# A change to a kernel

A Trainium2 kernel in Tile. Each change is traced through the code before it is run; then its result is given, and at the end why.

## The inputs

From the reference program:

~~~python
D_MODEL = 2048
BATCH = 1
SEQ = 512
DEPTH = 1
D_MIX = D_MODEL
D_CONV = D_MIX // 2
CONV_WIDTH = 3
N_HEADS = 8
HEAD_DIM = 128
D_ATTN = N_HEADS * HEAD_DIM
N_KV_HEADS = 2
GQA_GROUP = N_HEADS // N_KV_HEADS
D_KV = N_KV_HEADS * HEAD_DIM
N_BRANCH = 3
CMP_LEN = 32
CMP_STRIDE = 16
CMP_HIDDEN = 256
SLC_LEN = 64
N_SLC = 16
WINDOW = 512
Q_BLOCK = 128
ROPE_THETA = 10000.0
D_FF = 4 * D_MODEL
EPS = 1e-6
FORCE_BONUS = 1e4
D_IN = 3 * D_CONV + D_ATTN + 2 * N_BRANCH * D_KV + N_BRANCH * N_HEADS
kernel_name = "hybrid_shortconv_nsa_adaln_block"
_drawn_inputs = setup_inputs
def setup_inputs(seed: int = 0) -> dict:
    key = jax.random.key(seed)
    ks = jax.random.split(key, 24)
    f32 = jnp.float32
    def nrm(k, shape, s):
        return jax.random.normal(k, shape, f32) * s
    L = DEPTH
    return {
        "x": nrm(ks[0], (BATCH, SEQ, D_MODEL), 1.0),
        "c": nrm(ks[1], (BATCH, D_MODEL), 1.0),
        "w_ada": nrm(ks[2], (L, D_MODEL, 6 * D_MODEL), 0.5 * D_MODEL ** -0.5),
        "b_ada": nrm(ks[3], (L, 6 * D_MODEL), 0.02),
        "norm1_g": 1.0 + nrm(ks[4], (L, D_MODEL), 0.02),
        "w_in": nrm(ks[5], (L, D_MODEL, D_IN), D_MODEL ** -0.5),
        "conv_w": nrm(ks[6], (L, CONV_WIDTH, D_CONV), CONV_WIDTH ** -0.5),
        "conv_b": nrm(ks[7], (L, D_CONV), 0.02),
        "cmp_pe_k": nrm(ks[8], (L, CMP_LEN, HEAD_DIM), 0.1),
        "cmp_pe_v": nrm(ks[9], (L, CMP_LEN, HEAD_DIM), 0.1),
        "cmp_w1_k": nrm(ks[10], (L, CMP_LEN * HEAD_DIM, CMP_HIDDEN), (CMP_LEN * HEAD_DIM) ** -0.5),
        "cmp_w2_k": nrm(ks[11], (L, CMP_HIDDEN, HEAD_DIM), CMP_HIDDEN ** -0.5),
        "cmp_w1_v": nrm(ks[12], (L, CMP_LEN * HEAD_DIM, CMP_HIDDEN), (CMP_LEN * HEAD_DIM) ** -0.5),
        "cmp_w2_v": nrm(ks[13], (L, CMP_HIDDEN, HEAD_DIM), CMP_HIDDEN ** -0.5),
        "gnorm_conv_g": 1.0 + nrm(ks[14], (L, D_CONV), 0.02),
        "gnorm_attn_g": 1.0 + nrm(ks[15], (L, D_ATTN), 0.02),
        "w_out": nrm(ks[16], (L, D_MIX, D_MODEL), D_MIX ** -0.5),
        "norm2_g": 1.0 + nrm(ks[17], (L, D_MODEL), 0.02),
        "w_ff1": nrm(ks[18], (L, D_MODEL, D_FF), D_MODEL ** -0.5),
        "w_ff2": nrm(ks[19], (L, D_FF, D_MODEL), D_FF ** -0.5),
        "normf_g": 1.0 + nrm(ks[20], (D_MODEL,), 0.02),
    }
def setup_inputs(seed=0):
    import zlib
    import numpy as np
    out = dict(_drawn_inputs(seed))
    spreads = {}
    factors = {'norm1_g': 7.133,
     'conv_b': 191.53,
     'cmp_pe_k': 8.0,
     'cmp_pe_v': 13.234,
     'gnorm_conv_g': 112.316,
     'gnorm_attn_g': 109.901,
     'norm2_g': 18.091,
     'normf_g': 24.011}
    for name, (base, spread) in spreads.items():
        noise = np.random.default_rng([zlib.crc32(name.encode()), seed]).standard_normal(out[name].shape)
        drawn = base * np.exp(spread * noise) if base else spread * noise
        out[name] = __import__('jax').numpy.asarray(drawn.astype(out[name].dtype))
    for name, factor in factors.items():
        out[name] = (out[name] * factor).astype(out[name].dtype)
    return out
~~~

## The kernel

This version passes the check below. Parts that the changes do not touch are left out, as marked.

~~~python
import math
from itertools import cycle
from contextlib import ExitStack
import concourse.bass as bass
import concourse.tile as tile
from concourse import mybir
from concourse._compat import with_exitstack
F32 = mybir.dt.float32
F32R = mybir.dt.float32r
BF16 = mybir.dt.bfloat16
AF = mybir.ActivationFunctionType
OP = mybir.AluOpType
AX = mybir.AxisListType
P = 128
T = 512
D = 2048
NK = D // P
HD = 128
NG = 2
NR = 4
NQ = T // P
NCMP = (T - 32) // 16 + 1
EPS = 1e-6
NEG = -1e30
SCALE = HD ** -0.5
BLOB = 1072
SLOT = 1024
NMAIN = 29
NSIDE = 7
NWA = 8
NBANK = 6
NLATE = 14
NATT = 3
NGATE = 6
NWARM = 3
SLACK = 4.0
MARGIN = 6.0
FAST = 378e3
V_BADA, V_N1, V_CW, V_CB, V_GC, V_GA, V_N2, V_C, V_ID, V_END = \
    0, 96, 112, 136, 144, 152, 160, 176, 192, 320
C_COS, C_SIN, C_MASK, C_CMASK, C_ROW, C_END = 0, 512, 1024, 1152, 1280, 1281
M_SH1, M_SC1, M_G1, M_SH2, M_SC2, M_G2 = range(6)
W_A, W_F, W_V, W_T = 64, 128, 134, 256
def weave(ap, m):
    names = " ".join("xyz"[:len(ap.shape) - 2])
    return ap.rearrange(f"p {names} (a b i) -> p {names} a i b", b=2, i=m)
def plainly(ap, m):
    names = " ".join("xyz"[:len(ap.shape) - 2])
    return ap.rearrange(f"p {names} (a i b) -> p {names} a i b", b=2, i=m)
def by_block(ap, pattern="p (r b i) -> p r i b"):
    return ap.rearrange(pattern, b=2, i=W_A)
class Order:
    RATE = 340e3
# ... lines 54 to 56 left out
    def __init__(self, tc, tag, count, passes=1):
        self.tc, self.tag, self.count, self.passes = tc, tag, count, passes
        self.lane, self.kept, self.slack, self.table = 0, set(), 0.0, 0
        self.margin = 0.0
        self.column = 0.000441
        self.due, self.waits, self.lead = None, False, 0.0
        self.nodes, self.past, self.seen, self.rings = [], {}, {}, {}
        self.outer, self.loose = set(), False
        for e in ("tensor", "vector", "scalar", "sync", "gpsimd"):
            setattr(self, e, Order.Engine(self, e, getattr(tc.nc, e)))
    class Engine:
        def __init__(self, order, name, real):
            self.order, self.name, self.real = order, name, real
        def __getattr__(self, op):
            def record(*args, **kw):
                self.order.record(self.name, op, getattr(self.real, op), args, kw)
            return record
    @staticmethod
    def extent(ap):
        pat = list(ap.ap)
        if ap.space == bass.MemoryType.DRAM:
            return ap.name, ap.offset, ap.offset + sum((n - 1) * abs(s) for s, n in pat)
        if ap.space == bass.MemoryType.PSUM:
            return ap.name, 0, T
        lo = ap.offset % pat[0][0] if pat[0][0] else ap.offset
        return ap.name, lo, lo + sum((n - 1) * abs(s) for s, n in pat[1:])
    @staticmethod
    def width(ap):
        n = 1
        for _, c in list(ap.ap)[1:]:
            n *= c
        return n
# ... lines 89 to 123 left out
        read = {ap.name for ap in ins}
# ... lines 125 to 159 left out
    def keep(self, tile):
        self.kept.add(tile.name)
    def emit(self):
        nodes = self.nodes
        t, ideal, fixed, best = 0.0, {}, None, None
        for x in nodes:
            if x.eng == "tensor" and not x.loose:
                ideal[x.i] = t
                t += x.cost
            for i in x.preds:
                nodes[i].succs.append(x.i)
        for n in range(self.passes):
            total, out = self.plan(ideal, t, fixed)
            if best is None or total < best[0]:
                best = total, [(x.begin, x.i) for x in out]
            ideal = {x.i: x.begin for x in nodes if x.eng == "tensor" and not x.loose}
            t = total
            fixed = sorted(ideal, key=lambda i: (ideal[i], i)) if n % 2 == 0 else None
        self.total = best[0], sum(x.cost for x in nodes if x.eng == "tensor"), t
        for begin, i in best[1]:
            nodes[i].begin = begin
        prev = None
        for _, i in sorted(best[1]):
            ins = self.tc.keep_in_program_order(nodes[i].call())
            if nodes[i].born:
                if prev is not None:
                    self.tc.add_manual_dep(
                        ins.ins, prev.ins.name,
                        mybir.DependencyInfo(mybir.DependencyClass.NoSync, mybir.DependencyReason.DATA),
                        reason="slot order")
                prev = ins
# ... lines 191 to 277 left out
def hybrid_layer(ctx: ExitStack, tc: tile.TileContext, a, out):
    nc = tc.nc
    PSUM = bass.MemoryType.PSUM
    consts = ctx.enter_context(tc.tile_pool(name="consts", bufs=1))
    small = ctx.enter_context(tc.tile_pool(name="small", bufs=4))
    mainp = ctx.enter_context(tc.tile_pool(name="mainp", bufs=NMAIN))
    dram = ctx.enter_context(tc.tile_pool(name="dram", bufs=1, space=bass.MemoryType.DRAM))
    front = ExitStack()
    attc = front.enter_context(tc.tile_pool(name="attc", bufs=1))
    stage = front.enter_context(tc.tile_pool(name="stage", bufs=2))
    def slot(dtype=F32, name="m"):
        return mainp.tile([P, SLOT], dtype, name=name, tag="m")
    def pair(dtype=F32, name="m"):
        return slot(dtype, name)[:, :2 * T].rearrange("p (a b) -> p a b", a=2)
# ... lines 292 to 295 left out
    ts = [small.tile([P, T], F32, name="t", tag="t", bufs=5) for _ in range(5)]
    scr, temps = ts[0].bitcast(BF16), cycle(ts[1:])
    accums = cycle([small.tile([P, T], F32, name="sacc", tag="acc2k", bufs=2) for _ in range(2)])
    wraw = cycle([stage.tile([P, BLOB + 16], F32, name="raw", bufs=3) for _ in range(3)])
    whl = cycle([[stage.tile([P, BLOB + 16], F32R, name=n) for n in ("wh", "wl")] for _ in range(2)])
    accs = cycle([small.tile([P, 2], F32, name="acc") for _ in range(4)])
    def temp(shape=(P, T), dtype=F32, name=None):
        t = next(temps)[:, :math.prod(shape[1:])].bitcast(dtype)
        if len(shape) == 4:
            return t.rearrange("p (a b c) -> p a b c", b=shape[2], c=shape[3])
        return t if len(shape) == 2 else t.rearrange("p (a b) -> p a b", b=shape[2])
    def accum(name=None):
        return next(accums)
    class lane:
        def __init__(self, n):
            self.n = n
        def __enter__(self):
            self.n, order.lane = order.lane, self.n
        def __exit__(self, *_):
            order.lane = self.n
    class floating:
        def __enter__(self):
            order.loose = True
        def __exit__(self, *_):
            order.loose = False
    def weights(src, cols=1024, spare=False):
        raw = next(wraw)[:, :cols]
        nc.sync.dma_start(out=raw, in_=src)
        wh, wl = (slot(F32R, name="sw") for _ in range(2)) if spare else next(whl)
        wh, wl = wh[:, :cols], wl[:, :cols]
        nc.scalar.activation(wh, raw, AF.Copy)
        nc.vector.tensor_tensor(out=wl, in0=raw, in1=wh.bitcast(F32), op=OP.subtract)
        return wh, wl
    def split(dst, src):
        nc.scalar.activation(dst[:, 0], src, AF.Copy)
        nc.vector.tensor_tensor(out=dst[:, 1], in0=src, in1=dst[:, 0].bitcast(F32), op=OP.subtract)
    def mm3_low(ps, lh, ll, rh, rl, start, stop):
        nc.tensor.matmul(ps, lh, rl, start=start, stop=False)
        nc.tensor.matmul(ps, lh, rh, start=False, stop=False)
        nc.tensor.matmul(ps, ll, rh, start=False, stop=stop)
    def mm3(ps, lh, ll, rh, rl, start, stop, more=False, m=0):
        if m:
            ps, rh, rl = plainly(ps, m), weave(rh, m), weave(rl, m)
        nc.tensor.matmul(ps, lh, rh, start=start, stop=False, skip_group_check=more)
        nc.tensor.matmul(ps, lh, rl, start=False, stop=False, skip_group_check=more)
        nc.tensor.matmul(ps, ll, rh, start=False, stop=stop, skip_group_check=more)
    vec = consts.tile([P, V_END], F32, name="vec")
# ... lines 343 to 350 left out
    attc_cst = attc.tile([P, 320], F32, name="cst")
# ... lines 352 to 357 left out
    ones = consts.tile([P, P], F32, name="ones")
    nc.vector.memset(ones, 1.0)
    eps = consts.tile([P, 1], F32, name="eps")
    nc.vector.memset(eps, EPS)
    mod = consts.tile([P, 96], F32, name="mod")
    aff = consts.tile([P, 2 * NK], F32, name="aff")
    cs = [pair(name="cs") for _ in range(2)]
    sc = small.tile([P, NK], F32, name="sc", bufs=1)
# ... lines 366 to 370 left out
    nc.scalar.activation(small.tile([P, 1], F32, name="junk", bufs=1), th[:, 0:1], AF.Sqrt, scale=0.0, bias=eps)
# ... lines 372 to 375 left out
    def dot(w, i, acc, n, c=None, t=None):
        nc.vector.tensor_tensor_reduce(out=scr if t is None else t, in0=w,
                                       in1=(cs if c is None else c)[i].rearrange("p a b -> p (a b)"), scale=1.0,
                                       scalar=acc[:, 0:1] if i else vec[:, V_BADA + n:V_BADA + n + 1],
                                       op0=OP.mult, op1=OP.add,
                                       accum_out=mod[:, n:n + 1] if i else acc[:, 0:1])
    def ada_steps(n):
        acc = next(accs)
        for i in range(2):
            w = ring[turn[0] % (4 if 0 in part_done else NWA)]
            turn[0] += 1
            order.slack = 0.0 if n // NK in (M_SC1, M_SH1) else SLACK
            nc.sync.dma_start(out=w, in_=a["w_ada"][2 * n + i])
            order.slack = 0.0
            dot(w, i, acc, n)
            yield 1.25
    def col(which, k):
        return mod[:, which * NK + k:which * NK + k + 1]
    def row_norm(bank, square, width, dst, t0=0, t1=NQ):
        total = bank()
        for t in range(t0, t1):
            nc.tensor.matmul(total[:, t:t + 1], square[:, t * P:(t + 1) * P], ones[:, 0:1],
                             start=True, stop=True)
        return row_bcast(bank, total[:, t0:t1], width, dst[:, t0 * P:t1 * P])
    def row_bcast(bank, total, width, dst):
        n = total.shape[-1]
        rs = small.tile([P, NQ], F32, name="rs", bufs=3)[:, :n]
        nc.scalar.activation(rs, total, AF.Sqrt, scale=1.0 / width, bias=eps)
        nc.vector.reciprocal(rs, rs)
        ps = spread(bank, rs)
        if dst is not None:
            nc.scalar.activation(dst, ps[:, :n * P], AF.Copy)
        return ps
    def spread(bank, v):
        ps = bank()
        for n in range(v.shape[-1]):
            nc.tensor.matmul(ps[:, n * P:(n + 1) * P], v[:, n:n + 1].to_broadcast([P, P]), ident,
                             start=True, stop=True)
        return ps
    def modulate(x, k, which, sh):
        t = temp(name="tmod")[:, :x.shape[-1]]
        nc.scalar.activation(t, x, AF.Identity, scale=aff[:, which * NK + k:which * NK + k + 1],
                                 bias=col(sh, k))
        return t
    def scale_col(which, k, sc, g):
        nc.vector.scalar_tensor_tensor(out=aff[:, which * NK + k:which * NK + k + 1], in0=col(sc, k),
                                           scalar=1.0, in1=vec[:, g + k:g + k + 1], op0=OP.add, op1=OP.mult)
    proj = ExitStack()
    side = proj.enter_context(tc.tile_pool(name="side", bufs=NSIDE, reuse_waits="tile"))
    psp = proj.enter_context(tc.tile_pool(name="psp", bufs=8, space=PSUM))
    banks = cycle([psp.tile([P, T], F32, name="ps") for _ in range(8)])
    def bank():
        return next(banks)
# ... lines 429 to 431 left out
    def busy(x):
        nc.tensor.matmul(idle[:, :x.shape[-1]], ident, x, start=True, stop=True)
# ... lines 434 to 458 left out
    csd = [dram.tile([P, 2, T], F32, name=f"csd{i}") for i in range(2)]
# ... lines 460 to 465 left out
    def tokens(k, r):
        x = xs[k // 2][:, k % 2]
        if k < 3:
            nc.vector.scalar_tensor_tensor(out=x, in0=r, scalar=aff[:, k:k + 1], in1=x, op0=OP.mult, op1=OP.mult)
            h = side.tile([P, 2, T], F32R, name="h")
            nc.scalar.activation(h[:, 0], x, AF.Identity, bias=col(M_SH1, k))
            return h, x, col(M_SH1, k)
        nc.vector.tensor_tensor(out=x, in0=x, in1=r, op=OP.mult)
        h = side.tile([P, 2, T], F32R, name="h") if k < NSIDE else pair(F32R, name="h_m")
        t = modulate(x, k, 0, M_SH1)
        nc.scalar.activation(h[:, 0], t, AF.Copy)
        return h, t
    def low(h, t, sh=None):
        if sh is None:
            nc.vector.tensor_tensor(out=h[:, 1], in0=t, in1=h[:, 0].bitcast(F32), op=OP.subtract)
        else:
            nc.vector.scalar_tensor_tensor(out=h[:, 1], in0=t, scalar=sh, in1=h[:, 0].bitcast(F32), op0=OP.add,
                                               op1=OP.subtract)
        hs.append(h)
    def rope(dst, ps, turned=False):
# ... lines 486 to 497 left out
        yield 0.65
    def rope_split(dst, ps, scale):
        t = temp(name="rs2")
        yield from rope(t, ps, True)
        nc.scalar.activation(dst[:, 0], t, AF.Copy, scale=scale)
        yield 0.0
        nc.vector.scalar_tensor_tensor(out=dst[:, 1], in0=t, scalar=scale, in1=dst[:, 0].bitcast(F32),
                                           op0=OP.mult, op1=OP.subtract)
        yield 0.65
    kc, kwin = [], []
    kslc = [attc.tile([P, 2, 32 + T], F32R, name=f"kslc{g}") for g in range(NG)]
    def keys():
        kk = pair(name="kc")
        kc.extend(kk[:, g] for g in range(NG))
        for g in range(NG):
            yield from rope(kc[g], part[0, g])
        for g in range(NG):
            kwin.append(pair(F32R, name="kwin"))
            pairs = [rope_split(kslc[g][:, :, 32:], part[0, 4 + g], 1.0),
                     rope_split(kwin[g], part[0, 6 + g], 1.0)]
            for a_, b_ in zip(*pairs):
                yield a_ + b_
# ... lines 520 to 540 left out
    def blob(s):
        return weights(a[steps[s][0]][steps[s][1]])
# ... lines 543 to 545 left out
    rs = row_bcast(bank, total.rearrange("p (t c) -> p t c", c=P)[:, :, 0], D, None)
# ... lines 547 to 549 left out
    nc.scalar.activation(small.tile([P, 1], F32, name="junk", bufs=1), eps, AF.Tanh)
# ... lines 551 to 618 left out
    def other():
        return next(others)
# ... lines 621 to 633 left out
    def more_ada(n):
        for _ in range(min(n, len(todo))):
            m, acc = todo.pop(0), next(accs)
            for i in range(2):
                w = ring[turn[0] % 4]
                turn[0] += 1
                order.slack = SLACK
                nc.sync.dma_start(out=w, in_=a["w_ada"][2 * m + i])
                order.slack = 0.0
                dot(w, i, acc, m)
# ... lines 644 to 646 left out
    def tick():
        if background:
            try:
                with lane(-1):
                    next(background[0])
            except StopIteration:
                background.pop(0)
    def project(src, tiles):
        ps = bank()
        for half in range(2):
            wh, wl = ahead.pop() if ahead else weights(src(half))
            for j in range(8):
                k = half * 8 + j
                s = slice(j * P, (j + 1) * P)
                mm3(ps, wh[:, s], wl[:, s], tiles[k][:, 0], tiles[k][:, 1], k == 0, k == NK - 1, m=W_A)
            tick()
            more_ada(1)
        return ps
    vcmp = attc.tile([P, NG, 2, P], F32R, name="vcmp")
# ... lines 666 to 668 left out
    attc.tile([P, 56], F32, name="fill")
# ... lines 670 to 713 left out
        nc.scalar.activation(tt, tt, AF.Tanh, scale=math.sqrt(2.0 / math.pi))
# ... lines 715 to 760 left out
        nc.scalar.activation(z, v, AF.Identity, scale=cw[2], bias=vec[:, V_CB + j:V_CB + j + 1])
# ... lines 762 to 775 left out
    gates = attc.tile([P, NQ, NG, NR, 3], F32, name="gates")
    vv, vps = {}, []
    def gate(g, t):
        return gates[:, t, g].rearrange("p r b -> p (r b)")
    def open_gate(g, t):
        nc.vector.tensor_scalar(gate(g, t), gate(g, t), 1.0, 0.5, op0=OP.add, op1=OP.mult)
    def hold(g, t, src):
        if t % 2 == 0:
            vps.append(pair(F32R, name="vv").rearrange("p h (t c) -> p h t c", t=2))
        vv[g, t] = vps[-1][:, :, t % 2]
        split(vv[g, t], src[:, :256])
    def values(g):
        pv = [both[i] for i in (4, 6, 7, 5)] if g else [bank() for _ in range(NQ)]
        for n, blk in enumerate(range(4) if g == 0 else (2, 3, 1, 0)):
# ... lines 790 to 799 left out
            if g == 0 and blk == 1:
                with floating():
                    row_norm(other, sacc, 1024, rc)
                    nc.scalar.activation(small.tile([P, 1], F32, name="junk", bufs=1), rc[:, 0:1], AF.Tanh)
# ... lines 804 to 815 left out
    def head(n):
        q = pair(F32R, name="q")
        for _ in rope_split(q, raws[n], SCALE):
            pass
        qs.append(q)
    def mixed(j):
        y = ys[j // 2][:, j % 2]
        nc.vector.scalar_tensor_tensor(out=y, in0=y, scalar=vec[:, V_GC + j:V_GC + j + 1], in1=rc,
                                       op0=OP.mult, op1=OP.mult)
        m = pair(F32R, name="mix")
        split(m, y)
        mix.append(m)
    def heads(g):
        for n in range(g * NR, g * NR + NR):
            head(n)
            yield
    def between():
        yield from heads(0)
        for j in range(8):
            mixed(j)
            if j % 2:
                yield
# ... lines 838 to 871 left out
    pa = att.enter_context(tc.tile_pool(name="pa", bufs=8, reuse_waits="tile"))
    pss = att.enter_context(tc.tile_pool(name="pss", bufs=3, space=PSUM, reuse_waits="tile"))
    psw = att.enter_context(tc.tile_pool(name="psw", bufs=2, space=PSUM, reuse_waits="tile"))
    psv = att.enter_context(tc.tile_pool(name="psv", bufs=1, space=PSUM, reuse_waits="tile"))
    pst = att.enter_context(tc.tile_pool(name="pst", bufs=2, space=PSUM, reuse_waits="tile"))
    ssq = attc.tile([P, NG, NQ], F32, name="ssq")
# ... lines 878 to 884 left out
    pws = cycle([psw.tile([P, T], F32, name="pw") for _ in range(2)])
    scores = cycle([pss.tile([P, T], F32, name="s") for _ in range(3)])
    turned = cycle([pst.tile([P, T], F32, name="pt") for _ in range(2)])
    pvs = cycle([psv.tile([P, T], F32, name="pv")])
    ps_ = cycle([pa.tile([P, T], F32, name="p") for _ in range(8)])
    tts = cycle([pa.tile([P, 2, T], F32R, name="tt", bufs=3) for _ in range(3)])
    pcs = cycle([attc.tile([P, NR + 3, 32], F32, name="pc", bufs=2) for _ in range(2)])
    srs = cycle([attc.tile([P, P], F32, name="sr")])
    cols4 = {n: cycle([small.tile([P, NR], F32, name=n) for _ in range(4)]) for n in ("nm", "sm", "cf")}
# ... lines 894 to 909 left out
    def attention(g, qb):
        L = (qb + 1) * P
# ... lines 912 to 986 left out
        for n, (_, v) in enumerate(jobs):
# ... lines 988 to 1018 left out
    tot = small.tile([P, NQ], F32, name="tot", bufs=1)
# ... lines 1020 to 1043 left out
    ffp = ffn.enter_context(tc.tile_pool(name="ffp", bufs=2, reuse_waits="tile"))
    psf = ffn.enter_context(tc.tile_pool(name="psf", bufs=8, space=PSUM, reuse_waits="tile"))
    HT = T // 2
    rw = cycle([ffp.tile([P, 1024], F32, name="rw", bufs=6) for _ in range(6)])
    ffp.tile([P, 48], F32, name="skip", bufs=1)
    gt = cycle([ffp.tile([P, 2, 2, HT], F32R, name="gt", bufs=3) for _ in range(3)])
    raw12 = cycle([ffp.tile([P, 1024], F32, name="gt", bufs=3) for _ in range(3)])
    gb = cycle([ffp.tile([P, 2, HT], F32R, name="gb", bufs=1)])
    p1s = cycle([ffp.tile([P, HT], F32, name="p1", bufs=3) for _ in range(3)])
    sg = {t: cycle([ffp.tile([P, 1024], d, name="sg", bufs=2) for _ in range(2)])
          for t, d in (("first", F32R), ("sums", F32))}
    hl = cycle([ffp.tile([P, n], F32R, name=f"hl{n}", bufs=b) for n, b in ((2176, 2), (2128, 1))
                for _ in range(b)])
    banks = cycle([psf.tile([P, T], F32, name="pf") for _ in range(8)])
    LO, HI = slice(0, HT), slice(HT, T)
    halves = (LO, HI)
    whole = slice(0, T)
    def bankf():
        return next(banks)
    def raw_blob(src):
        raw = next(rw)
        nc.sync.dma_start(out=raw, in_=src)
        return raw
    def hl_tile(lo=0):
        t = next(hl)
        return t[:, lo:lo + 1024], t[:, lo + 1024:lo + 2048]
    def hl_split():
        t = next(hl)
        return [bass.AP(tensor=t.tensor, offset=t.offset + o, ap=[t.ap[0], [528, 2], [1, 512]]) for o in (0, 1088)]
    def columns(w, k):
        return w[:, k * P:(k + 1) * P] if len(w.shape) == 2 else w[:, k // 4, k % 4 * P:(k % 4 + 1) * P]
    def hilo(dst, src, minus=False):
        if len(dst[0].shape) == 3:
            src = src.rearrange("p (a b) -> p a b", a=2)
        if minus:
            nc.scalar.activation(dst[0], src, AF.Copy, scale=-1.0)
            nc.vector.scalar_tensor_tensor(out=dst[1], in0=src, scalar=-1.0, in1=dst[0].bitcast(F32),
                                           op0=OP.mult, op1=OP.subtract)
        else:
            nc.scalar.activation(dst[0], src, AF.Copy)
            nc.vector.tensor_tensor(out=dst[1], in0=src, in1=dst[0].bitcast(F32), op=OP.subtract)
        return dst
    def square_into(sacc, xm, c, first):
        def like(v):
            return v if len(xm.shape) == 2 else v.rearrange("p (c t) -> p c t", c=2)
        if first:
            nc.scalar.activation(like(sacc[:, c]), xm, AF.Square)
        else:
            sq = temp(name="sq")[:, c]
            nc.scalar.activation(like(sq), xm, AF.Square)
            nc.vector.tensor_tensor(out=sacc[:, c], in0=sacc[:, c], in1=sq, op=OP.add)
    def residual(ps, m, c):
        xm = x1[m // 4 * 2 + m % 2][:, :, m // 2 % 2]
        if c == whole:
            ps = ps.rearrange("p (c t) -> p c t", c=2)
        else:
            xm = xm[:, int(c != LO)]
        nc.vector.scalar_tensor_tensor(out=xm, in0=ps, scalar=col(M_G1, m), in1=xm,
                                       op0=OP.mult, op1=OP.add)
        square_into(sacc, xm, c, m == 0)
    late_ada(len(behind), 4, nc.sync)
    x1d = [dram.tile([P, 2, 2, HT], F32, name=f"x1d{i}") for i in range(NK // 2)]
    sacc = accum()
# ... lines 1107 to 1118 left out
    for i in range(8):
# ... lines 1120 to 1123 left out
        elif i == 4:
            dst = [next(gt).rearrange("p a b c -> p (a b c)")
                   for _ in range(2)]
        else:
            dst = [slot(F32R, name="kw")[:, :1024] for _ in range(2)]
        kept.append(hilo(dst, raw_blob(a["w_oa2"][i])))
    def late_out(hf):
# ... lines 1131 to 1138 left out
        for i in range(8):
            c = halves[hf]
            residual(ps[i // 2][:, halves[i % 2]], 8 + i, c)
            if i % 4 > 1:
                j = 4 + i // 4 * 2 + i % 2
                nc.gpsimd.dma_start(out=x1d[j][:, hf], in_=x1[j][:, hf])
    B1, U6, T5, B2, T7, B3, T4, G12 = range(8)
    r2 = accum("rc")
    tok = [[None] * 4 for _ in range(7)]
    def tslot():
        return slot(F32R, name="tk")[:, :4 * HT].rearrange("p (k h t) -> p k h t", k=2, h=2)
    def tsplit(dst, src):
        nc.scalar.activation(dst[:, :, 0], src, AF.Copy)
        nc.vector.tensor_tensor(out=dst[:, :, 1], in0=src, in1=dst[:, :, 0].bitcast(F32), op=OP.subtract)
    def sub(dst, x, y, op=OP.subtract):
        nc.vector.tensor_tensor(out=dst, in0=x, in1=y, op=op)
    def normed(i, hf):
        c = halves[hf]
        x = x1[i][:, hf]
        t = temp((P, 2, HT), name="xr")
        nc.vector.tensor_tensor(out=t, in0=x, in1=r2[:, None, c].to_broadcast([P, 2, HT]), op=OP.mult)
        for j in range(2):
            k = i // 2 * 4 + i % 2 + 2 * j
            nc.scalar.activation(x[:, j], t[:, j], AF.Identity, scale=aff[:, NK + k:NK + k + 1],
                                 bias=col(M_SH2, k))
    def half_norm(hf, dst):
        with floating():
            row_norm(bankf, sacc, D, dst, 2 * hf, 2 * hf + 2)
    def low_tokens():
        for i in range(8):
            normed(i, 0)
            b = (B1, B2)[i % 2]
            tok[b][i // 2] = tslot()
            tsplit(tok[b][i // 2], x1[i][:, 0])
    def high_tokens():
        for q in range(4):
            tok[T5][q], tok[B3][q] = tslot(), tslot()
            t5 = temp((P, 2, HT), name="t5")
            for u in range(2):
                normed(2 * q + u, 1)
            sub(t5, x1[2 * q][:, 1], x1[2 * q][:, 0])
            tsplit(tok[B3][q], x1[2 * q + 1][:, 1])
            tsplit(tok[T5][q], t5)
        for q in range(4):
            t7, u6, t4 = [temp((P, 2, HT), name="t") for _ in range(3)]
            x, y = x1[2 * q], x1[2 * q + 1]
            sub(t7, x[:, 1], y[:, 1])
            sub(u6, x[:, 0], t7)
            sub(t4, y[:, 0], u6)
            for i, t in ((T7, t7), (U6, u6), (T4, t4)):
                tok[i][q] = tslot()
                tsplit(tok[i][q], t)
    def plus(dst, x, src):
        if src is None:
            sub(dst, dst, x, OP.add)
        else:
            nc.gpsimd.dma_start(out=dst, in_=src, accum_op=OP.add)
    def operands(raw, minus=False, reset=False, have=None, add=None):
        a11, a21, a22, a12 = raw
        s1, s2 = [next(sg["sums"]) for _ in range(2)]
        sub(s1, a21, a22, OP.add)
        sub(s2, s1, a11, OP.add)
        yield hilo(hl_split() if reset else hl_tile(), a11)
        yield hilo(hl_tile(), s2)
# ... lines 1203 to 1209 left out
    def run(ps, w, toks, first, last, base=0, n=8, c=LO):
        wh, wl = w
        for k in range(n):
            t = toks[k // 2][:, k % 2]
            mm3(ps[:, c], columns(wh, base + k), columns(wl, base + k), t[:, 0], t[:, 1], first and k == 0, last and k == n - 1, True, W_F)
    CHAIN = {B1: ("a", True, False), U6: ("b", True, False), T5: ("c", True, False),
             B2: ("a", False, True), T7: ("b", False, False), B3: ("c", False, True),
             T4: ("b", False, True)}
    gd = [[[dram.tile([P, 2, 2, HT], F32R, name=f"g{f}_{i}_{j}") for j in range(2)] for i in range(8)]
          for f in range(8)]
    def outcome(p, x, y, zv):
        store = nc.sync if p >= 30 else nc.gpsimd
        if p >= 28:
            for src, idx in ((x, (B1, B2)), (y, (B3, G12))):
                g = next(gt)
                tsplit(g, src)
                for j in range(2):
                    store.dma_start(out=gd[7][idx[j]][p % 4 // 2][:, p % 2].bitcast(F32), in_=g[:, j].bitcast(F32))
            return
        z, v = zv
        sub(z[:, 0], x[:, 0], y[:, 1])
        sub(z[:, 1], y[:, 1], y[:, 0])
        sub(v[:, 0], z[:, 0], y[:, 0], OP.add)
        sub(v[:, 1], x[:, 1], v[:, 0])
        for src, idx in ((x, (B1, B2)), (z, (T5, T7)), (v, (U6, T4))):
            g = next(gt)
            tsplit(g, src)
            for j in range(2):
                store.dma_start(out=gd[p // 4][idx[j]][p % 4 // 2][:, p % 2].bitcast(F32), in_=g[:, j].bitcast(F32))
        g = next(gb)
        split(g, y[:, 0])
        store.dma_start(out=gd[p // 4][B3][p % 4 // 2][:, p % 2].bitcast(F32), in_=g.bitcast(F32))
    def ff1(p):
        raw = [raw_blob(a["w_f1"][p, b]) for b in range(4)]
        ps = {}
        x, y = temp((P, 2, HT), name="gx"), temp((P, 2, HT), name="gy")
        for i, w in enumerate(operands(raw, True, p % 4 == 3, add=[a["w_f1"][p, b] for b in (0, 3)] if p < 29 else None)):
            ch, first, last = CHAIN[i]
            if first:
                ps[ch] = bankf()
            run(ps[ch], w, tok[i], first, True)
            b = ps[ch][:, :HT]
            if i == B1:
                p1 = next(p1s)
                nc.scalar.activation(p1, b, AF.Copy)
            elif i == U6:
                sub(y[:, 1], p1, b)
            elif i == T5:
                sub(y[:, 0], b, p1, OP.add)
            elif i == B2:
                nc.scalar.activation(x[:, 0], b, AF.Relu)
            elif i == T7:
                sub(y[:, 0], b, y[:, 0])
            elif i == B3:
                sub(y[:, 1], b, y[:, 1], OP.add)
                nc.scalar.activation(y, y, AF.Relu)
                nc.scalar.activation(y, y, AF.Square)
            elif i == T4:
                sub(x[:, 1], b, p1)
                nc.scalar.activation(x[:, 1], x[:, 1], AF.Relu)
        nc.scalar.activation(x, x, AF.Square)
        outcome(p, x, y, [temp((P, 2, HT), name="gz") for _ in range(2)])
    A11, A21, A22, A12 = range(4)
    NP = 2
    plan = [(p, b, i, u, 0, i == B1) for p in range(NP)
            for b, i, u in ((A11, B1, 0), (A21, B1, 1), (A12, B2, 0), (A22, B2, 1))]
    for p, blobs in ((1, (A21, A12, A22, A11)), (0, (A21, A22, A11, A12))):
        for n, b in enumerate(blobs):
            u = int(b in (A21, A22))
            plan.append((p, b, T5 if b in (A11, A21) else B3, u, 1,
                         all((c in (A21, A22)) != u for c in blobs[:n])))
    makes = {0: (5,), 2: (6,), 4: (7,), 8: (11,), 9: (14,), 10: (15,)}
    stay = {8: 5, 9: 6, 10: 7, 12: 1, 13: 3}
    made, results, firsts = {}, {}, {}
    spare = slot(name="snap")[:, :1024]
    gsums = [spare[:, j * HT:(j + 1) * HT] for j in (2, 3)]
    def make(n):
        p, b = plan[n][:2]
        if n == 1:
            dst = [next(sg["first"]) for _ in range(2)]
        elif n == 3:
            dst = [next(gt).rearrange("p a b c -> p (a b c)")
                   for _ in range(2)]
        else:
            dst = hl_tile() if n % 4 else hl_split()
        made[n] = hilo(dst, raw_blob(a["w_f1"][p, b]))
    def results_of(p):
        x, y, z, v = [temp((P, 2, HT)) for _ in range(4)]
        for u in range(2):
            nc.scalar.activation(x[:, u], results[p, u][:, LO], AF.Relu)
            sub(y[:, 1 - u], firsts[p, u], results[p, u][:, HI], OP.add)
        nc.scalar.activation(x, x, AF.Square)
        nc.scalar.activation(y, y, AF.Relu)
        nc.scalar.activation(y, y, AF.Square)
        outcome(p, x, y, (z, v))
    def gate_part(s):
        gsum, b = gsums[s // 8 % 2], s % 8
        order.margin = MARGIN
        nc.sync.dma_start(out=spare[:, :T], in_=a["w_gate"][s])
        order.margin = 0.0
        for j in range(2):
            w, c = spare[:, j * HT:(j + 1) * HT], sc[:, 2 * b + j:2 * b + j + 1]
            if b + j == 0:
                nc.vector.tensor_scalar(gsum, w, c, None, op0=OP.mult)
            else:
                nc.vector.scalar_tensor_tensor(out=gsum, in0=w, scalar=c, in1=gsum, op0=OP.mult, op1=OP.add)
    def gate_sum(n):
        total, gsum = bankf(), gsums[n % 2]
        m = M_G2 * NK + NK - NGATE + 2 * n
        for i in range(2):
            nc.tensor.matmul(total[:, i:i + 1], gsum[:, i * P:(i + 1) * P], ones[:, 0:1], start=True, stop=True)
        nc.vector.tensor_tensor(out=mod[:, m:m + 2], in0=total[:, :2], in1=vec[:, V_BADA + m:V_BADA + m + 2],
                                op=OP.add)
    def part(n):
        p, b, i, u, hf, first = plan[n]
        if hf == 0 and first:
            results[p, u] = bankf()
        run(results[p, u], made[stay.get(n, n)], tok[i], first, True, c=halves[hf])
        if i == B1:
            firsts[p, u] = spare[:, (2 * p + u) * HT:(2 * p + u + 1) * HT] if p < 2 \
                else next(p1s)
            nc.scalar.activation(firsts[p, u], results[p, u][:, LO], AF.Copy)
        for m in makes.get(n, ()):
            make(m)
# ... lines 1334 to 1355 left out
    xt = []
    base = [spare[:, j * T:(j + 1) * T] for j in range(2)]
    gdr = dram.tile([NK, P], F32, name="gdr")
    def part_of(h, t, U, u):
        return xt[4 * U + 2 * h + t][:, u * T:(u + 1) * T]
    def turned(ps, w, toks, t, c, first, last):
        for k in range(2):
            s = slice(k * T, (k + 1) * T)
            x = toks[c][:, k].rearrange("p h (i b) -> p h b i", b=2)[:, :, t]
            mm3(ps, x[:, 0], x[:, 1], w[0][:, s], w[1][:, s], first and k == 0, last and k == 1, True, W_T)
    def blocks(n):
        src = a["w_f2"][n]
        a11, a21, a22, s = [], [], [], []
        for c in range(2):
            for tiles, b in ((a21, 1), (a22, 2), (a11, 0)):
                tiles.append(raw_blob(src[b, c]))
            s.append(next(sg["sums"]))
            sub(s[c], a21[c], a22[c], OP.add)
        yield [hilo(hl_tile(), s[c]) for c in range(2)]
        for c in range(2):
            sub(s[c], s[c], a11[c], OP.add)
            plus(a21[c], None, src[0, c])
        yield [hilo(hl_tile(), s[c]) for c in range(2)]
# ... lines 1379 to 1381 left out
        for c in range(2):
            nc.sync.dma_start(out=a12[c], in_=src[3, c])
        for x in (a11, a21, a12, a22, s):
            yield [hilo(hl_tile(), x[c]) for c in range(2)]
    CHAIN = ((T5, "c", True), (U6, "b", True), (B1, "a", True), (T7, "b", False), (B2, "a", False),
             (T4, "b", False), (B3, "c", False))
    GOES = {U6: (1, 0, True, True), T5: (1, 1, True, True), B2: (0, 0, False, True), T7: (1, 1, False, False),
            B3: (1, 0, False, False), T4: (0, 1, False, True)}
    def seven(f, U):
        ps = {}
        for (i, ch, first), ws in zip(CHAIN, blocks(2 * f + U)):
            if first:
                ps[ch] = [bankf() for _ in range(2)]
            for c, w in enumerate(ws):
                for t in range(2):
                    turned(ps[ch][t], w, tok[i], t, c, first and c == 0, c == 1)
            for t in range(2):
                b = ps[ch][t]
                if i == B1:
                    x = base[2 * U + t]
                    if f == 0:
                        nc.scalar.activation(x, b, AF.Copy)
                    else:
                        sub(x, b, x, OP.add)
                    continue
                h, u, neg, new = GOES[i]
                x = part_of(h, t, U, u)
                if new and f == 0:
                    nc.scalar.activation(x, b, AF.Copy, scale=-1.0 if neg else 1.0)
                else:
                    sub(x, x, b, OP.subtract if neg else OP.add)
    def add_base(U):
        for t in range(2):
            b = base[2 * U + t]
            for h, u, neg in ((1, 0, False), (1, 1, True), (0, 1, True)):
                x = part_of(h, t, U, u)
                sub(x, x, b, OP.subtract if neg else OP.add)
    def residual_of(h, t, U, u, xr):
        ps = next(turns)
        for i in range(4):
            nc.tensor.transpose(ps[:, i * P:(i + 1) * P], xr[i % 2][:, h, i // 2, t * P:(t + 1) * P], ident)
        return ps
    def gated(x, h, t, U, u, xr):
        sub(x, x, gate[U][:, u * T:(u + 1) * T], OP.mult)
        sub(x, x, residual_of(h, t, U, u, xr), OP.add)
    def squares(x, h, t, n):
        nc.scalar.activation(temp(name="sq")[:, :x.shape[-1]], x, AF.Square, accum_out=ssum[2 * h + t][:, n:n + 1])
    pieces = [(h, t) for h in range(2) for t in range(2)]
    def residuals(U, u):
        xr = [slot(name="xr")[:, :1024].rearrange("p (c j t) -> p c j t", c=2, j=2) for _ in range(2)]
        for j in range(2):
            nc.sync.dma_start(out=xr[j], in_=x1d[4 * U + 2 * u + j])
        return xr
    def gate_later(U, u, last=False):
        xr = residuals(U, u)
        for h, t in pieces:
            def job(h=h, t=t):
                x = part_of(h, t, U, u)
                gated(x, h, t, U, u, xr)
                if not last:
                    squares(x, h, t, 2 * U + u)
            waiting.append(job)
    def some(n):
        for _ in range(min(n, len(waiting))):
            waiting.pop(0)()
    def four(U, u):
        src = a["w_f2"][14 + U]
        jobs = [(k, b, c) for k, b in enumerate((1, 2) if u else (0, 3)) for c in range(2)]
        if (U, u) != (1, 1):
            ps = [next(outs) for _ in pieces]
            for k, b, c in jobs:
                w = hilo(hl_tile(), raw_blob(src[b, c]))
                for n, (h, t) in enumerate(pieces):
                    turned(ps[n], w, quads[h][k], t, c, k == c == 0, k == c == 1)
                some(1)
            for n, (h, t) in enumerate(pieces):
                x = part_of(h, t, U, u)
                sub(x, x, ps[n], OP.add)
            gate_later(U, u)
            return
        held = [hl_tile() for _ in range(3)] + [[slot(F32R, name="hw")[:, :1024] for _ in range(2)]]
        ws = [hilo(dst, raw_blob(src[b, c])) for dst, (_, b, c) in zip(held, jobs)]
        for h, t in pieces:
            ps = next(outs)
            for w, (k, b, c) in zip(ws, jobs):
                turned(ps, w, quads[h][k], t, c, k == c == 0, k == c == 1)
            some(2)
            step = HT if (h, t) == pieces[-1] else T
            for n in range(T // step):
                c = slice(n * step, (n + 1) * step)
                x, y = part_of(h, t, U, u)[:, c], temp(name="gb")[:, :step]
                sub(y, ps[:, c], gate[U][:, u * T:(u + 1) * T][:, c], OP.mult)
                sub(x, x, y, OP.add)
                squares(x, h, t, 3 + n)
            finish(h, t, 3 + T // step)
    def finish(h, t, n):
        i = 2 * h + t
        rs = small.tile([P, NQ], F32, name="rs", bufs=3)[:, :1]
        nc.vector.tensor_reduce(out=rs, in_=ssum[i][:, :n], axis=AX.X, op=OP.add)
        nc.scalar.activation(rs, rs, AF.Sqrt, scale=1.0 / D, bias=eps)
        nc.vector.reciprocal(rs, rs)
        for U in range(2):
            x = xt[4 * U + i]
            if n > 4 and U == 0:
                sub(x, x, normg[0], OP.mult)
                nc.scalar.activation(x, x, AF.Copy, scale=rs[:, 0:1])
            else:
                nc.vector.scalar_tensor_tensor(out=x, in0=x, scalar=rs[:, 0:1], in1=normg[U], op0=OP.mult, op1=OP.mult)
            nc.sync.dma_start(out=out[i][:, U * 1024:(U + 1) * 1024], in_=x)
    for f in range(7):
        for i, _, _ in CHAIN:
            for j in range(2):
                tok[i][j] = tslot()
                nc.sync.dma_start(out=tok[i][j].bitcast(F32), in_=gd[f][i][j].bitcast(F32))
        for U in range(2):
            if f == 0:
                xt += [slot(name="xt")[:, :1024] for _ in range(4)]
                if U:
                    base += [next(temps) for _ in range(2)]
                    temps = cycle([next(temps) for _ in range(3)])
            seven(f, U)
        if f == 1:
            nc.sync.dma_start(out=gdr.rearrange("k p -> p k"), in_=mod[:, M_G2 * NK:])
    quads = [[None] * 2 for _ in range(2)]
    for i, (h, k) in ((B1, (0, 0)), (B2, (0, 1)), (G12, (1, 0)), (B3, (1, 1))):
        quads[h][k] = [tslot() for _ in range(2)]
        for j in range(2):
            nc.sync.dma_start(out=quads[h][k][j].bitcast(F32), in_=gd[7][i][j].bitcast(F32))
    def over_tokens(src, name):
        tiles = []
        for U in range(2):
            tiles.append(slot(name=name)[:, :1024])
            nc.sync.dma_start(out=tiles[-1], in_=bass.AP(tensor=src.tensor, offset=src.offset + U * 1024, ap=[[0, P], [1, 1024]]))
        return tiles
    gate = over_tokens(gdr, "gate")
    normg = over_tokens(a["normf"], "normg")
    ssum = [small.tile([P, 8], F32, name="ssum", bufs=4) for _ in range(4)]
    last8 = [bankf() for _ in range(8)]
    outs, turns = cycle(last8[:6]), cycle(last8[6:])
    waiting = []
    for U in (1, 0):
        add_base(U)
    gate_later(1, 1, True)
    for U in range(2):
        for u in range(2):
            four(U, u)
    order.emit()
    ffn.close()
def _stored(np, m):
    return np.arange(2 * m).reshape(m, 2).T.reshape(-1)
def _in_turn(np, m):
    return np.arange(2 * m).reshape(2, m).T.reshape(-1)
# ... lines 1534 to 1550 left out
def _layouts(np, x, c, w_ada, b_ada, norm1_g, w_in, conv_w, conv_b, cmp_pe_k, cmp_pe_v, cmp_w1_k,
             cmp_w2_k, cmp_w1_v, cmp_w2_v, gnorm_conv_g, gnorm_attn_g, w_out, norm2_g, w_ff1, w_ff2,
             normf_g):
    def tiles(w):
        k, n = w.shape
        h = k // 1024
        return w.reshape(h, 8, P, n // P, P).transpose(3, 0, 2, 1, 4).reshape(h * n // P, P, 1024)
    def cols(v):
        return v.reshape(-1, P).T
    def quads(w):
        w = w.reshape(-1, 2, 2, P, 1024)
        return np.stack([w[:, 0, 0], w[:, 1, 0], w[:, 1, 1], w[:, 0, 1]], axis=1)
    w_in = w_in[0]
    d = {"cst": _shape_constants(np)}
    xt = x[0].T.reshape(NK // 2, 2, P, T).transpose(0, 2, 1, 3)
    d["xt"] = xt.reshape(NK // 2, P, 2, T // P, P)[..., _stored(np, W_A)].reshape(xt.shape)
    d["xr"] = xt.reshape(NK // 2, P, 2, 2, T // 2)[..., _in_turn(np, W_F)].reshape(xt.shape)
    early = D * 6 - P * NGATE
    d["w_ada"] = w_ada[0][:, :early].T.reshape(-1, P, 2, 1024).transpose(0, 2, 1, 3).reshape(-1, P, 1024)
# ... lines 1570 to 1587 left out
    d["w_oa2"] = tiles(w_out[0][1024:, 1024:])
    d["w_f1"] = quads(w_ff1[0].reshape(8, 2, P, 32, 2, P).transpose(3, 4, 1, 2, 0, 5))
    f2 = w_ff2[0].reshape(8, 2, 2, 2, P, 2, 2, T)[..., _stored(np, W_T)].transpose(0, 5, 6, 3, 1, 4, 2, 7)
    f2 = f2.reshape(16, 2, 2, 2, P, 1024)
# ... lines 1592 to 1594 left out
OUT_SHAPE = (NQ, P, D)
def unpack(out):
    import numpy as np
    once = _in_turn(np, W_F)
    full = np.empty((2, T // 2, D), out.dtype)
    full[:, once] = out.reshape(2, T // 2, D)
    return full.reshape(1, T, D)
def kernel(**inputs):
# ... lines 1603 to 1608 left out
    args = {k[3:]: nc.dram_tensor(k, v.shape, mybir.dt.from_np(v.dtype), kind="ExternalInput").ap()
            for k, v in arrays.items()}
    out = nc.dram_tensor("out", OUT_SHAPE, F32, kind="ExternalOutput").ap()
# ... lines 1612 to 1616 left out
~~~

## The check

Each version is built for the chip and then run in the instruction-level simulator with its race detector on. The run must end, and the outputs must be finite and agree with the reference within bounds. A version can fail by a data race, a semaphore race, a deadlock, NaN or inf, wrong values, a read of memory that it has not written, or a refusal by the build. The simulator fills memory that was never written with NaN and refuses most reads of bytes that still belong to an earlier tile. Tile gives a tile its slot at its first write; tiles of one tag take their slots in the order in which the code first writes them, while other ready work may be reordered; a deadlock over slots is found when the kernel is built.

## Change 1, to the kernel above

~~~diff
--- before.py
+++ after.py
@@ -1144,7 +1144,7 @@
                 nc.gpsimd.dma_start(out=x1d[j][:, hf], in_=x1[j][:, hf])
     B1, U6, T5, B2, T7, B3, T4, G12 = range(8)
     r2 = accum("rc")
-    tok = [[None] * 4 for _ in range(7)]
+    tok = [[None] * 4 for _ in range(8)]
     def tslot():
         return slot(F32R, name="tk")[:, :4 * HT].rearrange("p (k h t) -> p k h t", k=2, h=2)
     def tsplit(dst, src):
@@ -1219,13 +1219,6 @@
           for f in range(8)]
     def outcome(p, x, y, zv):
         store = nc.sync if p >= 30 else nc.gpsimd
-        if p >= 28:
-            for src, idx in ((x, (B1, B2)), (y, (B3, G12))):
-                g = next(gt)
-                tsplit(g, src)
-                for j in range(2):
-                    store.dma_start(out=gd[7][idx[j]][p % 4 // 2][:, p % 2].bitcast(F32), in_=g[:, j].bitcast(F32))
-            return
         z, v = zv
         sub(z[:, 0], x[:, 0], y[:, 1])
         sub(z[:, 1], y[:, 1], y[:, 0])
@@ -1236,9 +1229,10 @@
             tsplit(g, src)
             for j in range(2):
                 store.dma_start(out=gd[p // 4][idx[j]][p % 4 // 2][:, p % 2].bitcast(F32), in_=g[:, j].bitcast(F32))
-        g = next(gb)
-        split(g, y[:, 0])
-        store.dma_start(out=gd[p // 4][B3][p % 4 // 2][:, p % 2].bitcast(F32), in_=g.bitcast(F32))
+        for j, i in enumerate((B3, G12) if p >= 28 else (B3,)):
+            g = temp((P, 2, HT), F32R, name="g12") if j else next(gb)
+            split(g, y[:, j])
+            store.dma_start(out=gd[p // 4][i][p % 4 // 2][:, p % 2].bitcast(F32), in_=g.bitcast(F32))
     def ff1(p):
         raw = [raw_blob(a["w_f1"][p, b]) for b in range(4)]
         ps = {}
@@ -1447,25 +1441,27 @@
     def four(U, u):
         src = a["w_f2"][14 + U]
         jobs = [(k, b, c) for k, b in enumerate((1, 2) if u else (0, 3)) for c in range(2)]
-        if (U, u) != (1, 1):
+        if u == 0:
             ps = [next(outs) for _ in pieces]
             for k, b, c in jobs:
                 w = hilo(hl_tile(), raw_blob(src[b, c]))
                 for n, (h, t) in enumerate(pieces):
                     turned(ps[n], w, quads[h][k], t, c, k == c == 0, k == c == 1)
-                some(1)
+                some(2)
             for n, (h, t) in enumerate(pieces):
                 x = part_of(h, t, U, u)
                 sub(x, x, ps[n], OP.add)
             gate_later(U, u)
             return
+        for i in range(4):
+            waiting.append(lambda x=xt[i]: sub(x, x, normg[0], OP.mult))
         held = [hl_tile() for _ in range(3)] + [[slot(F32R, name="hw")[:, :1024] for _ in range(2)]]
         ws = [hilo(dst, raw_blob(src[b, c])) for dst, (_, b, c) in zip(held, jobs)]
         for h, t in pieces:
             ps = next(outs)
             for w, (k, b, c) in zip(ws, jobs):
                 turned(ps, w, quads[h][k], t, c, k == c == 0, k == c == 1)
-            some(2)
+            some(len(waiting) if h == t == 1 else 3)
             step = HT if (h, t) == pieces[-1] else T
             for n in range(T // step):
                 c = slice(n * step, (n + 1) * step)
@@ -1480,19 +1476,23 @@
         nc.vector.tensor_reduce(out=rs, in_=ssum[i][:, :n], axis=AX.X, op=OP.add)
         nc.scalar.activation(rs, rs, AF.Sqrt, scale=1.0 / D, bias=eps)
         nc.vector.reciprocal(rs, rs)
-        for U in range(2):
-            x = xt[4 * U + i]
-            if n > 4 and U == 0:
-                sub(x, x, normg[0], OP.mult)
-                nc.scalar.activation(x, x, AF.Copy, scale=rs[:, 0:1])
-            else:
-                nc.vector.scalar_tensor_tensor(out=x, in0=x, scalar=rs[:, 0:1], in1=normg[U], op0=OP.mult, op1=OP.mult)
-            nc.sync.dma_start(out=out[i][:, U * 1024:(U + 1) * 1024], in_=x)
+        x = xt[4 + i]
+        for u in (1, 0):
+            y, g = x[:, u * T:(u + 1) * T], normg[1][:, u * T:(u + 1) * T]
+            nc.vector.scalar_tensor_tensor(out=y, in0=y, scalar=rs[:, 0:1], in1=g, op0=OP.mult, op1=OP.mult)
+            if i == 3 or u == 0:
+                y = y if i == 3 else x
+                nc.sync.dma_start(out=out[i][:, 1024 + (u if i == 3 else 0) * T:2048 if u or i < 3 else 1024 + T], in_=y)
+        x = xt[i]
+        nc.scalar.activation(x, x, AF.Copy, scale=rs[:, 0:1])
+        nc.scalar.dma_start(out=out[i][:, :1024], in_=x)
+    def load(f, i):
+        for j in range(2):
+            tok[i][j] = tslot()
+            nc.sync.dma_start(out=tok[i][j].bitcast(F32), in_=gd[f][i][j].bitcast(F32))
     for f in range(7):
         for i, _, _ in CHAIN:
-            for j in range(2):
-                tok[i][j] = tslot()
-                nc.sync.dma_start(out=tok[i][j].bitcast(F32), in_=gd[f][i][j].bitcast(F32))
+            load(f, i)
         for U in range(2):
             if f == 0:
                 xt += [slot(name="xt")[:, :1024] for _ in range(4)]
@@ -1502,11 +1502,8 @@
             seven(f, U)
         if f == 1:
             nc.sync.dma_start(out=gdr.rearrange("k p -> p k"), in_=mod[:, M_G2 * NK:])
-    quads = [[None] * 2 for _ in range(2)]
-    for i, (h, k) in ((B1, (0, 0)), (B2, (0, 1)), (G12, (1, 0)), (B3, (1, 1))):
-        quads[h][k] = [tslot() for _ in range(2)]
-        for j in range(2):
-            nc.sync.dma_start(out=quads[h][k][j].bitcast(F32), in_=gd[7][i][j].bitcast(F32))
+    for i, _, _ in CHAIN:
+        load(7, i)
     def over_tokens(src, name):
         tiles = []
         for U in range(2):
@@ -1516,15 +1513,19 @@
     gate = over_tokens(gdr, "gate")
     normg = over_tokens(a["normf"], "normg")
     ssum = [small.tile([P, 8], F32, name="ssum", bufs=4) for _ in range(4)]
+    add_base(1)
+    seven(7, 0)
+    load(7, G12)
+    quads = [[tok[B1], tok[B2]], [tok[G12], tok[B3]]]
+    add_base(0)
     last8 = [bankf() for _ in range(8)]
     outs, turns = cycle(last8[:6]), cycle(last8[6:])
     waiting = []
-    for U in (1, 0):
-        add_base(U)
+    for u in range(2):
+        gate_later(0, u)
     gate_later(1, 1, True)
-    for U in range(2):
-        for u in range(2):
-            four(U, u)
+    for u in range(2):
+        four(1, u)
     order.emit()
     ffn.close()
 def _stored(np, m):
~~~

### Trace

1. Hunks in order.
   - `tok` grows from 7 to 8 rows.
   - `outcome` loses its `p >= 28` branch. All p now store B1, B2, T5, T7, U6, T4, B3, and p >= 28 also stores G12 through a `temp` in F32R.
   - `four`: the whole-bank path is taken for `u == 0`, with `some(2)`. The held path gains four lambdas on xt[0..3] and `some(len(waiting) if h == t == 1 else 3)`.
   - `finish`: U=1 columns are scaled by half, U=0 columns are only multiplied by rs, and the second store goes to the scalar queue.
   - `load(f, i)` is factored out. f = 7 loads the CHAIN tokens, then `seven(7, 0)` runs, and G12 is loaded later.
   - The tail runs `gate_later(0,0)`, `(0,1)`, `(1,1,True)`, then `four(1,0)`, `four(1,1)`.

2. Who writes gd[7]? p = 28..31 gives `p // 4` = 7. x goes to B1/B2, z to T5/T7, v to U6/T4. y[:, 0] goes to B3 and y[:, 1] to G12, for tiles `p % 4 // 2` = 0, 1 and halves `p % 2`. `load(7, i)` reads the seven CHAIN indices plus G12 with j = 0, 1. Every byte has a writer under that name, and y[:, 1] is only read by the subtractions before `split(g, y[:, j])`.

3. Is the g12 temp safe? `temp((P, 2, HT), F32R)` takes 512 columns, bitcast and viewed as [P, 2, 256], the shape of a gb tile. x, y, z and v are the preceding four draws. The ring length is partly left out. With four buffers g12 lands on x, whose last reader is an earlier `tsplit`; with five it lands on a separate one. In neither case is it y. ScalarE and VectorE write SBUF here and the DMA moves float32 to float32, so no cast is needed on the sync queue.

4. Does the seven-product scheme hold with `w_f2[14]`, which `four` used as plain blocks? From `outcome`: T5 = B11-B12, T7 = B12-B22, U6 = B11-B12+B22, T4 = B21-U6. From `blocks`: S = a21+a22, then S+a11, then a11, a21+a11, a12 and a22; the last operand depends on left-out lines. Take h=1, u=1:
   - -T5·S + (U6·(S+a11) + T7·(a21+a11)) - B11·a11.
   - The B11 terms are -S + S + a11 - a11 = 0.
   - The B12 terms are S - (S+a11) + a21+a11 = a21.
   - The B22 terms are S+a11-a21-a11 = a22.
   
   That equals a21·B12 + a22·B22 with plain stored blocks. So `seven(7, 0)` reads the layout that `four` reads, unless the left-out lines of `_layouts` treat 14 apart.

5. Are the bases added at the right time? `add_base(1)` precedes `seven(7,0)`, which touches only base[0], base[1] and xt[0..3]. `add_base(0)` follows it. U=1 has f = 0..6 in its base and gets f = 7 from `four(1, u)`. Each is added once.

6. Do the 29 main slots suffice? xt 8, snap 1, f=7 tokens 14, gate 2 and normg 2 make 27; G12 brings 29. After `seven(7,0)`, T5, U6, T7 and T4 release 8, giving 21. Three `residuals` give 27, less the snap after `add_base(0)` = 26. `gate_later(1,0)` comes after eight jobs that finish two xr pairs and `gate[0]`: 26 - 5 + 2 = 23. The hw pair gives 25. No cycle appears from these counts.

7. Now run the job queue. Before `four(1,0)`, `waiting` holds (0,0)×4, (0,1)×4, (1,1)×4 = 12. `jobs` for u = 0 has 2 blocks × 2 c = 4 entries, and `some(2)` runs 8, so (0,0) and (0,1) are finished. Left is (1,1)×4. Then `gate_later(U, u)` appends (1,0)×4, so 8 are queued, the (1,1) ones first.

8. In `four(1,1)` four lambdas are appended: 12.
   - Piece (0,0): `some(3)` runs (1,1)#1, #2, #3.
   - Piece (0,1): runs (1,1)#4, (1,0)#1, #2.
   - Piece (1,0): runs (1,0)#3, #4, lambda for xt[0].
   - Piece (1,1): runs the remaining three lambdas.
   
   All 20 jobs are drained, but their timing against `finish` must be checked.

9. Which columns of ssum[0] exist when piece (0,0) ends? `squares(x, h, t, 2 * U + u)` writes column 0 from (0,0), column 1 from (0,1) and column 2 from (1,0). The (1,1) jobs carry `last=True` and write none. The piece loop itself does `squares(x, h, t, 3 + n)` with one step: column 3. Then the unchanged `finish(h, t, 3 + T // step)` gives n = 4 and reads `ssum[i][:, :n]` = columns 0..3. Column 2 of ssum[0] comes from (1,0)#1, which only runs in piece (0,1), after this reduce in code order.

10. Could anything else have written it? `ssum` is four fresh tiles of tag "ssum", bufs=4, from `small`, with no memset. Within these tiles the printed writers are `squares` alone. The queue is touched only by `gate_later`, `some` and the append. `record` is left out, but a scheduler that respects data order keeps the later write after the earlier read; it has no reason to pull it ahead.

11. Was the old order different? Before, the (1,1) jobs drained in `four(0,0)`, and the queue at `four(1,1)` held only (1,0)×4. `some(2)` then ran #1 and #2 before `finish(0,0)`. The count was met then; now the four unfinished (1,1) jobs stand in front.

12. Other pieces. Piece (0,1) has its column 2, since #2 ran in its own turn. Piece (1,0) has #3. Piece (1,1) has #4. The lambda for xt[0] runs in piece (1,0), after `finish(0,0)` has scaled and stored xt[0] without normg. xt[1] is likewise stored by `finish(0,1)` first, and xt[2] too. Those outputs lack the norm gain, a wrong-value fault behind the first one. Also, part (1,0) of xt[4] is multiplied and stored before its gate and residual.

13. `finish` ranges: for i = 3, u = 1 stores 1536:2048 and u = 0 stores 1024:1536; for i < 3 it is 1024:2048 once, after both halves. Legal.

14. Forecast. The first fault met on every schedule that keeps code dependences is the `tensor_reduce` over ssum[0][:, :4] with column 2 never written. The simulator's fill there is NaN; the origin of the fault is the unwritten read. The missing gains in out[0..2] come behind it as wrong values.

Verdict before the run: it reads memory that it has not written, or goes out of bounds (chance of passing: 3 in 100).

### Result

The version read memory that it had not written, or went out of bounds.

~~~text
RuntimeError: Attempt to read data for sbuf tensor ssum_5871 (id: 435) accessed memory that's partially uninitialized
~~~

## Why change 1 failed

Another version passed the same check. Against the failing version (the hunks that bear on the fault; 5 others are left out):

~~~diff
--- before.py
+++ after.py
@@ -1434,6 +1440,8 @@
                 gated(x, h, t, U, u, xr)
                 if not last:
                     squares(x, h, t, 2 * U + u)
+                if (U, u) == (0, 1):
+                    sub(xt[2 * h + t], xt[2 * h + t], normg[0], OP.mult)
             waiting.append(job)
     def some(n):
         for _ in range(min(n, len(waiting))):
@@ -1441,27 +1449,25 @@
     def four(U, u):
         src = a["w_f2"][14 + U]
         jobs = [(k, b, c) for k, b in enumerate((1, 2) if u else (0, 3)) for c in range(2)]
-        if u == 0:
+        if (U, u) != (1, 1):
             ps = [next(outs) for _ in pieces]
             for k, b, c in jobs:
                 w = hilo(hl_tile(), raw_blob(src[b, c]))
                 for n, (h, t) in enumerate(pieces):
                     turned(ps[n], w, quads[h][k], t, c, k == c == 0, k == c == 1)
-                some(2)
+                some(1)
             for n, (h, t) in enumerate(pieces):
                 x = part_of(h, t, U, u)
                 sub(x, x, ps[n], OP.add)
             gate_later(U, u)
             return
-        for i in range(4):
-            waiting.append(lambda x=xt[i]: sub(x, x, normg[0], OP.mult))
         held = [hl_tile() for _ in range(3)] + [[slot(F32R, name="hw")[:, :1024] for _ in range(2)]]
         ws = [hilo(dst, raw_blob(src[b, c])) for dst, (_, b, c) in zip(held, jobs)]
         for h, t in pieces:
             ps = next(outs)
             for w, (k, b, c) in zip(ws, jobs):
                 turned(ps, w, quads[h][k], t, c, k == c == 0, k == c == 1)
-            some(len(waiting) if h == t == 1 else 3)
+            some(2)
             step = HT if (h, t) == pieces[-1] else T
             for n in range(T // step):
                 c = slice(n * step, (n + 1) * step)
@@ -1513,19 +1520,15 @@
     gate = over_tokens(gdr, "gate")
     normg = over_tokens(a["normf"], "normg")
     ssum = [small.tile([P, 8], F32, name="ssum", bufs=4) for _ in range(4)]
-    add_base(1)
-    seven(7, 0)
-    load(7, G12)
-    quads = [[tok[B1], tok[B2]], [tok[G12], tok[B3]]]
-    add_base(0)
     last8 = [bankf() for _ in range(8)]
     outs, turns = cycle(last8[:6]), cycle(last8[6:])
     waiting = []
-    for u in range(2):
-        gate_later(0, u)
+    for U in (1, 0):
+        add_base(U)
     gate_later(1, 1, True)
-    for u in range(2):
-        four(1, u)
+    for U in range(2):
+        for u in range(2):
+            four(U, u)
     order.emit()
     ffn.close()
 def _stored(np, m):
~~~

`squares(x, h, t, 2 * U + u)` is the only writer of `ssum` column 2, and it runs inside the (1,0) jobs. The failing version queues (0,0), (0,1) and (1,1), 12 jobs, before `four(1, 0)`. There `some(2)` runs four times and removes 8. The four (1,1) jobs stay in front, and `gate_later(U, u)` puts the (1,0) jobs behind them. In `four(1, 1)` the first piece calls `some(3)`, which runs only (1,1) jobs; these have `last=True` and write no column. The piece writes column 3, then `finish(0, 0, 4)` reduces `ssum[0][:, :4]`, whose column 2 has no writer yet. The message names `ssum_5871` as partially uninitialized; that it is `ssum[0]` is likely, by code order.

The deciding rule comes from the code: a deferred writer must be popped before its reader is issued. The repair queues (1,1) first and lets `four(0, 0)` drain it. `four(0, 1)` and `four(1, 0)` then drain the (0,0) and (0,1) jobs in the same way. Only (1,0) jobs are left at `four(1, 1)`, and `some(2)` runs the first two before `finish(0, 0, 4)`. That cures the order. The older kernel was protected in the same way. A chip would be harmed, by the code: the norm would add a stale value in place of one part's sum of squares (not run).

The trace in hindsight. The forecast was right. Steps 7 to 9 decided it: 12 queued, 8 removed, 8 after the append, 12 with the lambdas, and three (1,1) jobs popped before the reduce over columns 0 to 3. Step 10 relied on left-out `record` to keep the later write late; the message bears that out. Step 4 leaned on left-out `_layouts` and `blocks`, and step 6 on slot counts; the build did yield a program that ran up to this read, so a slot deadlock is excluded, but the values of `seven(7, 0)` stay open. The second fault, xt[0] to xt[2] stored before their `normg[0]` product, was not reached. The passing version lacks it: `(U, u) == (0, 1)` jobs apply the gain, and `four(1, 0)` drains them before any `finish`.

To carry over. When a change reorders or adds jobs on a first-in first-out list of deferred closures, or alters how many are popped, count by hand which jobs have run before each reader of their results, starting with the first piece.
